# A change to a kernel

A Trainium2 kernel in Tile. Each change is traced through the code before it is run; then its result is given, and at the end why.

## The inputs

From the reference program:

~~~python
D_MODEL = 1024
BATCH = 1
SEQ = 512
DEPTH = 2
DEC_BATCH = 8
DEC_SEQ = 8
PAST_LEN = 256
PAGE_SIZE = 128
PLE_DIM = 256
D_FF = 4 * D_MODEL
RMS_EPS = 1e-6
ROPE_THETA = 10000.0
N_HEADS = 16
HEAD_DIM = D_MODEL // N_HEADS
KV_HEADS = 4
Q_PER_KV = N_HEADS // KV_HEADS
Q_DIM = N_HEADS * HEAD_DIM
KV_DIM = KV_HEADS * HEAD_DIM
N_BRANCH = 3
CMP_BLOCK = 32
CMP_HIDDEN = 4 * HEAD_DIM
SEL_BLOCK = 64
CMP_PER_SEL = SEL_BLOCK // CMP_BLOCK
TOP_N = 16
WINDOW = 512
Q_BLOCK = 128
NSA_IN = Q_DIM + 6 * KV_DIM + N_BRANCH * N_HEADS
FORCED_CUR = 3e4
FORCED_FIRST = 2e4
HG_EXPAND = 128
HG_HEADS = D_MODEL // HG_EXPAND
HG_DK = HG_EXPAND
HG_DV = D_MODEL // HG_HEADS
HG_CHUNK = 64
HG_IN = 4 * D_MODEL
N_ATTN_LAYERS = (DEPTH + 1) // 2
N_REC_LAYERS = DEPTH // 2
kernel_name = 'nsa_hgrn2_hybrid_step'
_first_inputs = setup_inputs
_narrow_inputs = setup_inputs
~~~

The reference program's inputs, by name, type and shape:

~~~text
x_prompt: float32 [1, 512, 1024]
x_sample: float32 [8, 8, 1024]
cache_nsa_kv: float32 [1, 20, 128, 4, 4, 64]
state_nsa_win: float32 [1, 8, 256, 2, 4, 64]
state_hgrn: float32 [1, 8, 8, 128, 128]
page_table: int32 [8, 2]
p_prompt: float32 [2, 1, 512, 256]
p_sample: float32 [2, 8, 8, 256]
norm_mix: float32 [2, 1024]
norm_mlp: float32 [2, 1024]
norm_ple: float32 [2, 1024]
norm_final: float32 [1024]
nsa_w_in: float32 [1, 1024, 2608]
nsa_cmp_pe: float32 [1, 2, 32, 64]
nsa_cmp_w1: float32 [1, 2, 32, 64, 256]
nsa_cmp_w2: float32 [1, 2, 256, 64]
nsa_w_out: float32 [1, 1024, 1024]
hg_w_in: float32 [1, 1024, 4096]
hg_lb_logits: float32 [1, 1024]
hg_norm: float32 [1, 128]
hg_w_out: float32 [1, 1024, 1024]
mlp_w1: float32 [2, 1024, 4096]
mlp_w2: float32 [2, 4096, 1024]
ple_w_proj: float32 [2, 256, 1024]
ple_w_gate: float32 [2, 1024, 1024]
~~~

## The kernel

This version passes the check below. Parts that the changes do not touch are left out, as marked.

~~~python
from contextlib import ExitStack
import numpy as np
import concourse.bass as bass
import concourse.tile as tile
from concourse import mybir
F32 = mybir.dt.float32
F32R = mybir.dt.float32r
BF = mybir.dt.bfloat16
I32 = mybir.dt.int32
AF = mybir.ActivationFunctionType
OP = mybir.AluOpType
AX = mybir.AxisListType
PSUM = bass.MemoryType.PSUM
DRAM = bass.MemoryType.DRAM
TP, DB, DT = 512, 8, 8
NT = TP + DB * DT
H2 = NT // 2
D, KT = 1024, 8
NH, HD, KVH, PER = 16, 64, 4, 4
PAST = 256
TOFF = (0, 128, 256, 384, 448)
EPS = 1e-6
NEG = -1e30
# ... lines 24 to 36 stand in the diff
    return np.ascontiguousarray(w.reshape(k // 128, 128, m // 128, 128).transpose(2, 1, 0, 3))
def shape_constants():
    f32 = np.float32
    half = HD // 2
    inv = (f32(10000.0) ** (-np.arange(half, dtype=f32) / f32(half))).astype(f32)
    pos = np.concatenate([np.arange(TP), np.tile(PAST + np.arange(DT), DB)]).astype(f32)
    ang = (inv[:, None] * pos[None, :]).astype(f32)
    cos, sin = np.cos(ang).astype(f32), np.sin(ang).astype(f32)
    c = np.tile(cos, (4, 1))
    s = np.concatenate([-sin, sin, -sin, sin], 0)
    p = np.arange(128)
    cols = {}
    cols["ident"] = np.eye(128, dtype=f32)
    cols["causal"] = np.where(p[None, :] > p[:, None], f32(NEG), f32(0))
    t = np.arange(TP).reshape(4, 128)
# ... lines 52 to 54 left out
    cols["cmul"] = vis.astype(f32).transpose(1, 0, 2).reshape(128, 64)
    cols["hmask"] = (p[:, None] // 16 == np.arange(4)[None, :]).astype(f32)
    cols["dadd"] = np.where(np.arange(DT)[None, :] > (p % DT)[:, None], f32(NEG), f32(0))
    sq = np.zeros((128, DB), f32)
    for b in range(DB):
        sq[64 + b * DT:64 + (b + 1) * DT, b] = 1
    cols["seq"] = sq
    off, parts, at = {}, [], 0
    for k, v in cols.items():
        off[k] = (at, v.shape[1])
# ... lines 65 to 71 stand in the diff
        z = (s_ // (2 * m) == t_ // (2 * m)) & ((s_ // m) % 2 == 0) & ((t_ < TP) | (p[:, None] >= 64))
        lv.append(z)
    lv = np.concatenate(lv, 1).astype(np.int32)
    return off, np.ascontiguousarray(np.concatenate(parts, 1)), np.ascontiguousarray(np.stack([c, s], 1)), lv
OFF, CONST, ROPE, LEVELS = shape_constants()
def host_in(i):
    i = {k: np.asarray(v) for k, v in i.items()}
    a = {}
    x = np.concatenate([i["x_prompt"].reshape(TP, D), i["x_sample"].reshape(DB * DT, D)], 0)
    a["x"] = x.T.reshape(KT, 128, NT).transpose(1, 0, 2)
    p = np.concatenate([i["p_prompt"].reshape(2, TP, 256), i["p_sample"].reshape(2, DB * DT, 256)], 1)
# ... lines 83 to 92 left out
    a["w_o"] = pack(i["nsa_w_out"][0])
# ... lines 94 to 124 left out
OUTS = {
    "y": (128, KT, NT), "o_kc": (128, 2, NT), "o_vc": (128, 2, NT), "o_ks": (128, 2, NT), "o_kw": (128, 2, NT),
    "o_v": (NT, 512), "o_wk": (DB, 128, 2, 256), "o_wv": (DB, 256, 256),
    "o_sp": (8, 128, 128), "o_ss": (8, 128, 1024),
}
def host_out(r):
# ... lines 131 to 135 left out
    wk = r["o_wk"].transpose(0, 3, 2, 1).reshape(DB, 256, KVH, HD)
    wv = r["o_wv"].reshape(DB, 256, KVH, HD)
    return (
        y[:TP].reshape(1, TP, D), y[TP:].reshape(DB, DT, D),
        kv[:TP].reshape(1, 1, TP, 4, KVH, HD), kv[TP:].reshape(1, DB, DT, 4, KVH, HD),
        wn[:TP].reshape(1, 1, TP, 2, KVH, HD), np.stack([wk, wv], 2)[None],
        r["o_sp"].reshape(1, 1, 8, 128, 128),
        r["o_ss"].reshape(8, 128, DB, 128).transpose(2, 0, 1, 3)[None],
    )
def program(tc, A, O):
    nc = tc.nc
    ctx = ExitStack()
    pool = lambda n, bufs, **k: ctx.enter_context(tc.tile_pool(name=n, bufs=bufs, **k, reuse_waits="tile"))
    cst = pool("cst", 1)
    wp = pool("wp", 3)
    tmp = pool("tmp", 4)
# ... lines 152 to 159 stand in the diff
    def pair():
        return psum["d"].tile([128, 2, 512], F32, name="d")
    def bank():
        return psum["s"].tile([128, 512], F32, name="s")
    dr = pool("dr", 1, space=DRAM)
    V, S, G, T = nc.vector, nc.scalar, nc.gpsimd, nc.tensor
    def store(out, src):
        return nc.sync.dma_start(out, src)
    def load(out, src):
        return nc.sync.dma_start(out, src)
    def split_hi(out, src, scale=None):
        S.activation(out, src, AF.Copy, **({} if scale is None else {"scale": scale}))
    def split_lo(out, src, hi, on=None):
        (on or V).tensor_tensor(out, src, hi.bitcast(F32), op=OP.subtract)
    def piece(src, shape=(8, 128), lo_on=None, keep=None):
        n = int(np.prod(shape))
        raw = wp.tile([128, WCOL], F32, name="wr", bufs=4)
        if keep:
            hi, lo = [keep[0].tile([128, n], F32R, name=f"{z}{keep[1]}") for z in ("kh", "kl")]
        else:
            hi = wp.tile([128, WCOL], F32R, name="wh")
            lo = wp.tile([128, WCOL], F32R, name="wl")
        rs = raw[:, :n]
        load(rs, src)
        split_hi(hi[:, :n], rs)
        (lo_on or V).tensor_tensor(lo[:, :n], rs, hi[:, :n].bitcast(F32), op=OP.subtract)
# ... lines 186 to 205 stand in the diff
        for z in gens:
            yield from z
    def late():
        if hold["late"]:
            hold["late"].pop(0)()
    def two(ap):
        return ap.rearrange("p (h n) -> p h n", h=2)
    xq = pool("xq", 1)
    def new_xres():
        return xq.tile([128, 5120], F32, name="X")[:, :KT * NT].rearrange("p (k n) -> p k n", k=KT)
    def xpool(name, side):
        es = ExitStack()
        return es, es.enter_context(tc.tile_pool(name=name, bufs=1, side=side, reuse_waits="tile"))
# ... lines 219 to 225 stand in the diff
    load(gains, A["gains"])
    load(X[:, 0], A["x"][:, 0])
    first = [piece(A["w_k"][0])]
    for k in range(1, KT):
        load(X[:, k], A["x"][:, k])
# ... lines 231 to 238 stand in the diff
    def newton_rsqrt(y, a, w, n=128):
        ti = small.tile([128, 8], I32, name="nwi")[:n]
        u = small.tile([128, 8], F32, name="nwu")[:n]
        V.tensor_scalar(ti[:, :w], a.bitcast(I32), 1, None, op0=OP.arith_shift_right)
        V.tensor_scalar(y.bitcast(I32), ti[:, :w], -1, MAGIC, op0=OP.mult, op1=OP.add)
        for _ in range(3):
            V.tensor_tensor(u[:, :w], y, y, op=OP.mult)
            V.scalar_tensor_tensor(u[:, :w], u[:, :w], -0.5, a, op0=OP.mult, op1=OP.mult)
            V.scalar_tensor_tensor(y, u[:, :w], 1.5, y, op0=OP.add, op1=OP.mult)
    def norm_parts(m, gi, xh, xl):
        X = hold["X"]
        g = gains[:, gi, m:m + 1]
        S.activation(xh[:, m], X[:, m], AF.Copy, scale=g)
        V.scalar_tensor_tensor(xl[:, m], X[:, m], g, xh[:, m].bitcast(F32), op0=OP.mult, op1=OP.subtract)
    def norm_square(m, on):
        X = hold["X"]
        if m == 0:
            hold["ssq"] = cst.tile([128, NT], F32, name="ssq")
            S.activation(hold["ssq"], X[:, m], AF.Square)
        else:
            sq = tmp.tile([128, NT], F32, name="t")
            S.activation(sq, X[:, m], AF.Square)
            on.tensor_tensor(hold["ssq"], hold["ssq"], sq, op=OP.add)
    def norm_tile(m, gi, xh, xl):
        norm_parts(m, gi, xh, xl)
        norm_square(m, G if m < 7 else V)
    def norm_sums():
        p = bank()
        ssq = hold["ssq"]
        for j, o in enumerate(TOFF):
            T.matmul(p[:, j:j + 1], ssq[:, o:o + 128], ones[:, :1], start=True, stop=True)
        a = small.tile([128, 8], F32, name="na")
        V.tensor_scalar(a[:, :5], p[:, :5], 1.0 / D, EPS, op0=OP.mult, op1=OP.add)
        newton_rsqrt(RT[:, :5], a[:, :5], 5)
    def norm_spread(whole=False):
        if whole:
            o = pair()
# ... lines 276 to 287 stand in the diff
        hold["late"] = [norm_sums, norm_spread]
    def new_x(p):
        return p.tile([128, KT, NT], F32R, name="xh"), p.tile([128, KT, NT], F32R, name="xl")
    xh, xl = new_x(p0)
    for m in range(KT):
        norm_parts(m, 0, xh, xl)
    load(con, A["const"])
    V.tensor_copy(identb, ident)
    first.append(piece(A["w_k"][1]))
    for m in range(KT):
# ... lines 298 to 319 stand in the diff
        es = nes
        npool = lambda n, bufs, e=es: e.enter_context(tc.tile_pool(name=n, bufs=bufs, side="right", reuse_waits="tile"))
        kk2 = at.tile([128, 2, 2, NT], F32, name="kk")
        kS, kW = kk2[:, :, 0], kk2[:, :, 1]
        vL = at.tile([128, 512], F32, name="vL")
        gate = at.tile([128, 5, 48], F32, name="gate")
        kcP = at.tile([128, 4, 128], F32, name="kcP")
        G.memset(kcP, 0.0)
        kcD = at.tile([128, 2, DB, 8], F32, name="kcD")
        vcS = at.tile([128, 4, 128], F32R, name="vcS")
        vR = dr.tile([DB, 24, 256], F32, name="vR")
        rope = at.tile([128, 2, NT], F32, name="rope")
        load(rope, A["rope"])
        npage = A["cache"].shape[0]
        pid = cst.tile([1, 16], I32, name="pid")
        load(pid, A["pages"])
        def page(i, lo, n):
            v = nc.sync.value_load(pid[0:1, i:i + 1], min_val=0, max_val=npage - 1)
            return A["cache"][bass.ds(v, 1)].rearrange("o p c -> (o p) c")[:, lo:lo + n]
        def rope_out(p, out, scale, on=V):
            sw = tmp.tile([128, NT], F32, name="t")
            t1 = tmp.tile([128, NT], F32, name="t")
            for q in range(4):
                o = q ^ 1
                S.activation(two(sw[q * 32:q * 32 + 32]), p[o * 32:o * 32 + 32], AF.Copy, scale=scale)
            V.scalar_tensor_tensor(two(t1), p, scale, two(rope[:, 0]), op0=OP.mult, op1=OP.mult)
            G.tensor_tensor(sw, sw, rope[:, 1], op=OP.mult)
# ... lines 347 to 367 left out
        def comp_h(kind, cd):
            src = (kC, vC)[kind]
            ci = wp.tile([128, WCOL], F32, name="wr", bufs=4)[:, :1024].rearrange("p (l n) -> p l n", l=16)
# ... lines 371 to 376 left out
            for q in range(4):
# ... lines 378 to 381 left out
                dst = lambda z: z[:, :, 64:320].rearrange("p l (i n) -> p l i n", i=16)
# ... lines 383 to 386 left out
                hi, lo = piece(A["w_c1"][kind, q], (4, 2, 128), lo_on=G)
# ... lines 388 to 400 left out
        def comp_k(cd):
# ... lines 402 to 405 left out
            for r in range(2):
                rows = slice(r * 64, r * 64 + 64)
# ... lines 408 to 436 left out
        for m, (out, name) in enumerate(outs):
            wait.append((k_proj(m), out, name, m % 2))
# ... lines 439 to 443 left out
            while wait and not hold["late"]:
                p, out, name, i = wait.pop(0)
# ... lines 446 to 455 left out
        def v_proj(c):
# ... lines 457 to 460 left out
            for n in (3, 3, 2):
                hi, lo = piece(A["w_v"][c, :, k0:k0 + n], (n, MCOL))
                for kk in range(n):
                    k = k0 + kk
                    for j, o in enumerate(TOFF):
                        sl = slice(o, o + 128)
# ... lines 467 to 471 left out
        def v_out(c, acc):
# ... lines 473 to 475 left out
            for j in range(5):
                r = RT[:, j:j + 1]
                if j < 4:
                    vt = tmp.tile([128, NT], F32, name="t")[:, :256]
                else:
                    vt = vL[:, c * 256:c * 256 + 256]
# ... lines 482 to 495 left out
        st = {}
        ON = [(V, G)[i] for i in ON_POOL]
        def q_steps(m):
            hi, lo = piece(A["w_q"][m], lo_on=G)
# ... lines 500 to 504 left out
        def run(gen):
            for _ in gen:
                pass
        def cmp_steps(g):
# ... lines 509 to 516 left out
            four = lambda z: z.rearrange("p (j h n) -> p j h n", j=4, h=4)
# ... lines 518 to 544 left out
        def decode_steps():
# ... lines 546 to 553 left out
            for b in range(DB):
                kk = wp.tile([128, WCOL], F32, name="dk", tag="wr", bufs=4)
                kw = kk[:, :528].rearrange("p (g n) -> p g n", g=2)
                ks = kk[:, 528:].rearrange("p (g n) -> p g n", g=2)
# ... lines 558 to 622 left out
            st["ol"] = p0.tile([128, KT, NT], F32R, name="ol", tag="xh")
# ... lines 624 to 627 left out
        def group_ops(g):
# ... lines 629 to 641 left out
            src = kk2[me, gp, :, :TP]
# ... lines 643 to 704 left out
        def values(g, j, br, E):
# ... lines 706 to 712 left out
            def pc(ph):
                T.matmul(acc, vcS[:, g], ph, start=False, stop=True)
                lo_ = tmp.tile([128, NT], F32, name="t")[:64, :512]
                S.activation(lo_, acc[64:], AF.Copy)
                for r in range(2):
                    V.tensor_tensor(qT[r * 64:r * 64 + 64, g * 2:g * 2 + 2, j * 128:j * 128 + 128],
                                    acc[:64].rearrange("p (a r q) -> p r a q", a=2, r=2)[:, r],
                                    lo_.rearrange("p (a r q) -> p r a q", a=2, r=2)[:, r], op=OP.add)
            for kt in range(j + 1):
                t = bank()
                for r in range(4):
                    T.transpose(t[:, r * 128:r * 128 + 128], E[:, r, kt * 128:kt * 128 + 128], ident)
                ph = pb.tile([128, 512], F32R, name="ph", bufs=PH_BUFS)
                pl = pb.tile([128, 512], F32R, name="pl", bufs=PH_BUFS)
                split_hi(ph, t)
                split_lo(pl, t, ph)
                products_of(lambda kt=kt, ph=ph, pl=pl: pv(kt, ph, pl), LAG)
                yield
            if br == 1:
                while ("pcT", g) not in st:
                    next(st["fill"])
                pm = tmp.tile([128, NT], F32, name="t")[:, :512]
                ph = pb.tile([128, 512], F32R, name="ph", bufs=PH_BUFS)
                G.tensor_tensor(pm[:64].rearrange("p (r q) -> p r q", r=4),
                                st["pcT", g][:, j, None, :].to_broadcast([64, 4, 128]),
                                hmask[:64, :, None].to_broadcast([64, 4, 128]), op=OP.mult)
                split_hi(ph[:64], pm[:64])
                G.tensor_tensor(ph[64:], pm[:64], ph[:64].bitcast(F32), op=OP.subtract)
                products_of(lambda: pc(ph), LAG)
                yield
# ... lines 743 to 749 stand in the diff
                for z in list(gens):
                    if next(z, z) is z:
                        gens.remove(z)
                st["due"] += rate
                while st["due"] >= 1:
                    st["due"] -= 1
                    next(st["fill"], None)
        for m in range(2):
            run(q_steps(m))
        st["ops", 0] = group_ops(0)
        for c in range(2):
            v_out(c, v_proj(c))
        store(O["o_v"][TP:], vL[64:])
# ... lines 763 to 767 left out
        gD = pb.tile([128, DB, 3], F32, name="gD", bufs=1)
        gsr = gs.rearrange("(b t) (h r) -> h t b r", b=DB, r=3)
        for h in range(NH):
            load(gD[h * 8:h * 8 + 8], gsr[h])
        banks(1, 6)
        EPLACE = {3: (0, 2048), 0: (4096, 4608), 2: (0, 1536), 1: (3072, 4096)}
        units = [(g, j, br) for g in range(4) for j in (3, 0, 2, 1) for br in range(2)]
        st["due"], st["pv"] = 0, []
        st["fill"] = chain_steps(cmp_steps(0), *[z for g in range(1, 4) for z in (q_steps(2 * g), q_steps(2 * g + 1), cmp_steps(g))],
                                 decode_steps(), first_out())
        Es = {}
        pend, plo, got = [], [], []
        st["parts"] = 0
        def parts():
            if ("q", 7) in st and "oh" not in st:
                st["oh"] = p0.tile([128, KT, NT], F32R, name="oh", tag="xl")
            while pend and "oh" in st:
                g = pend.pop(0)
                for k in (2 * g, 2 * g + 1):
                    split_hi(st["oh"][:, k, :TP], qT[:, k, :TP])
                plo.append(g)
            while plo and "ol" in st:
                g = plo.pop(0)
                st["parts"] += 1
                for k in (2 * g, 2 * g + 1):
                    ON[4 + (g == 3)].tensor_tensor(st["ol"][:, k, :TP], qT[:, k, :TP], st["oh"][:, k, :TP].bitcast(F32), op=OP.subtract)
        def start(i):
# ... lines 795 to 799 left out
            if (j, br) == (3, 0) and g:
                st["ops", g] = group_ops(g)
            return scores(i, g, j, br, st["ops", g])
        for _ in range(N0):
            next(st["fill"])
        weave([start(0)], RATE0)
        weave([start(1)], RATE0)
        for i, (g, j, br) in enumerate(units):
            weave([start(i + 2), values(g, j, br, Es.pop(i))], RATE[g])
            if (j, br) == (1, 1):
                pend.append(g)
                if g == 3:
                    products_of(None, 0)
# ... lines 813 to 818 stand in the diff
            load(hold["X"][:, k], A["x"][:, k])
        e1, p1 = xpool("x1", "left")
        add_out(A["w_o"], st["oh"], st["ol"], after(p1), got, (6, 7))
        es.close()
        return e1, p1
    def hgrn(after):
        es = ExitStack()
        hp = lambda n, bufs, e=es: e.enter_context(tc.tile_pool(name=n, bufs=bufs, side="right", reuse_waits="tile"))
        h1 = hp("h1", 1)
        h2e = ExitStack()
# ... lines 829 to 834 stand in the diff
            z = wp.tile([128, WCOL], I32, name="lraw", tag="wr", bufs=4)[:, :c1 - c0]
            load(z, A["levels"][:, c0:c1])
            V.tensor_copy(lev[:, c0:c1], z)
        hn = h1.tile([128, 1], F32, name="hn")
        load(hn, A["h_n"])
        seq = C("seq")
        lb = h1.tile([128, 4, 8], F32, name="lb")
        load(lb[:, 0], A["h_lb"][:, 0])
        V.tensor_tensor(lb[:, 1], lb[:, 0], lb[:, 0], op=OP.subtract)
        S.activation(lb[:, 1], lb[:, 1], AF.Exp)
        V.reciprocal(lb[:, 2], lb[:, 1])
        V.tensor_tensor(lb[:, 1], lb[:, 1], lb[:, 2], op=OP.mult)
        V.tensor_tensor(lb[:, 2], lb[:, 1], lb[:, 1], op=OP.subtract)
        V.tensor_scalar(lb[:, 3], lb[:, 2], -1.0, 1.0, op0=OP.mult, op1=OP.add)
        def values(c):
            w = [piece(A["h_i"][c, hf], (4, 256)) for hf in range(2)]
            cs = slice(c * 256, c * 256 + 256)
            for j, o in enumerate(TOFF):
                if j % 2 == 0:
                    z = pair()
                acc = z[:, j % 2, :256]
                for k in range(8):
                    hi, lo = [y[:, k % 4] for y in w[k // 4]]
                    sl = slice(o, o + 128)
                    T.matmul(acc, xh[:, k, sl], hi, start=k == 0, stop=False)
                    T.matmul(acc, xh[:, k, sl], lo, start=False, stop=False)
                    T.matmul(acc, xl[:, k, sl], hi, start=False, stop=k == 7)
                    if k % 2:
# ... lines 863 to 868 stand in the diff
            hi, lo = piece(src)
            o = pair()
            yield from dense_steps(hi, lo, xh, xl, (o[:, 0, :H2], o[:, 1, :H2]))
            late()
            got.append(o[:, :, :H2])
        def evac(p, name):
            t = h2.tile([128, NT], F32, name=name)
            V.tensor_tensor(two(t), p, two(R), op=OP.mult)
            return t
        def project(h):
            ps = []
# ... lines 880 to 889 stand in the diff
            f = h2.tile([128, NT], F32, name="f")
            S.activation(f, k, AF.Sigmoid)
# ... lines 892 to 898 stand in the diff
            yield from products(A["h_g"][h], ps)
            g = evac(ps[0], "g")
            sg = tmp.tile([128, NT], F32, name="t")
            S.activation(sg, g, AF.Sigmoid)
            V.scalar_tensor_tensor(g, g, hn, sg, op0=OP.mult, op1=OP.mult)
            gates[h] = g
            yield
        def out_parts(h, ks):
            if h == 0:
                hold["o"] = new_x(p2)
            oh, ol = hold["o"]
            for k in ks:
                split_hi(oh[:, k], oG[:, k])
                split_lo(ol[:, k], oG[:, k], oh[:, k])
            yield
        def out_sum(m, k0, k1):
            hi, lo = piece(A["h_o"][m, :, k0:k1], (k1 - k0, 128))
            oh, ol = hold["o"]
            o = pair()
            yield from dense_steps(hi, lo, oh[:, k0:k1], ol[:, k0:k1], (o[:, 0, :H2], o[:, 1, :H2]), nk=k1 - k0)
            X = hold["X"]
# ... lines 920 to 965 stand in the diff
                G.tensor_tensor(kv[:, :, 0], kv[:, :, 0], tv[:, :, 1:2].to_broadcast([128, w, m]), op=OP.mult)
                tn = h2.tile([128, w], F32, name=f"T{lvl}")
                V.tensor_tensor(tn, tv[:, :, 0], tv[:, :, 1], op=OP.mult)
                Tm = tn
                if m == 4:
                    T8 = tn
                if lvl < 6:
                    yield
            states[h] = q, k, S0, At, Tm, T8
            yield
        def outputs(h):
            hv = slice(h * 128, h * 128 + 128)
            q, k, S0, At, Tm, T8 = states.pop(h)
            p, pk = bank(), bank()
            for c in range(4):
                T.transpose(p[:, c * 128:c * 128 + 128], k[:, c * 128:c * 128 + 128], ident)
            T.transpose(pk[:, :128], k[:, 448:], ident)
            kT = h2.tile([128, 5, 128], F32, name="kT", bufs=1)
            S.activation(kT[:, :4], four(p), AF.Copy)
            S.activation(kT[:, 4], pk[:, :128], AF.Copy)
            U = bank()
            for c in range(4):
                T.matmul(U[:, c * 128:c * 128 + 128], kT[:, c], vt[:, c, hv], start=True, stop=True)
            St = h2.tile([128, 4, 128], F32, name="St", bufs=1)
            V.tensor_copy(St[:, 0], U[:, :128])
            for c in range(1, 4):
                V.scalar_tensor_tensor(St[:, c], St[:, c - 1], Tm[:, c:c + 1], U[:, c * 128:c * 128 + 128],
                                       op0=OP.mult, op1=OP.add)
            store(O["o_sp"][h], St[:, 3])
            vm = h2.tile([128, DB, 128], F32, name="vm", bufs=1)
# ... lines 996 to 1015 stand in the diff
                T.matmul(Ud, kT[:, 4], vm[:, 4 * x:4 * x + 4], start=True, stop=True)
                for y in range(4):
                    b = 4 * x + y
                    V.scalar_tensor_tensor(S0[:, b], S0[:, b], T8[:, 64 + b:65 + b], Ud[:, y * 128:y * 128 + 128],
                                           op0=OP.mult, op1=OP.add)
            store(O["o_ss"][h], S0.rearrange("p b v -> p (b v)"))
            yield
            ss = small.tile([128, 16], F32, name="ss")
            o = h2.tile([128, 5, 128], F32, name="o", bufs=1)
            src = [(128, po[:, c * 128:c * 128 + 128]) for c in range(4)] + [(64, pod[:64, :128])]
            for c, (r, z) in enumerate(src):
                S.activation(o[:r, c], z, AF.Square, accum_out=ss[:r, c:c + 1])
            V.memset(ss[64:, 4:5], 0.0)
            V.tensor_scalar(ss[:, :5], ss[:, :5], 1.0 / 128, EPS, op0=OP.mult, op1=OP.add)
            newton_rsqrt(ss[:, 8:13], ss[:, :5], 5)
            for c, (r, z) in enumerate(src):
                S.activation(o[:r, c], z, AF.Copy, scale=ss[:r, 8 + c:9 + c])
            yield
            p, pk = bank(), bank()
            for c in range(4):
                T.transpose(p[:, c * 128:c * 128 + 128], o[:, c], ident)
            T.transpose(pk[:, :64], o[:64, 4], ident[:64, :64])
            g = gates.pop(h)
            V.tensor_tensor(oG[:, h, :TP], p, g[:, :TP], op=OP.mult)
# ... lines 1040 to 1055 stand in the diff
        weave([levels(0)], chain_steps(values(0), project(1)), HFILL0)
        for h in range(8):
            fill = [out_gate(h)]
            if h < 6:
                fill.append(project(h + 2))
            if h in VAT:
                fill.append(values(VAT.index(h) + 1))
            if h == 6:
                fill += [out_gate(7), out_parts(0, range(6))] + [out_sum(m, 0, 6) for m in range(PM6)]
            if h == 7:
                fill = [out_parts(6, [6])] + [out_sum(m, 0, 7) for m in range(PM6, PM7)]
            weave([outputs(h), levels(h + 1)] if h < 7 else [outputs(7)], chain_steps(*fill), HFILL)
        for _ in out_parts(7, [7]):
# ... lines 1069 to 1075 stand in the diff
                pass
            late()
            f(m)
        es.close()
# ... lines 1080 to 1090 stand in the diff
                p = dense(hi, lo, xh, xl)
                r = tmp.tile([128, NT], F32, name="t")
                r2 = tmp.tile([128, NT], F32, name="t")
                S.activation(two(r), p, AF.Relu)
                S.activation(hh[:, m], r, AF.Square)
                G.tensor_tensor(r2, r, r, op=OP.mult)
                split_lo(hl[:, m], r2, hh[:, m])
        def down(c):
            for m in range(8):
                hi, lo = piece(A["w2"][l, c, m])
                p = dense(hi, lo, *hid[c])
                X = hold["X"]
                t = tmp.tile([128, NT], F32, name="t")
                V.tensor_tensor(two(t), p, two(R2), op=OP.mult)
                V.tensor_tensor(X[:, m], X[:, m], t, op=OP.add)
# ... lines 1106 to 1112 stand in the diff
                up(c + 1)
            down(c)
        es.close()
    def ple(l, after):
        es = ExitStack()
        q = es.enter_context(tc.tile_pool(name="ple", bufs=1, reuse_waits="tile"))
        pt = q.tile([128, 2, NT], F32, name="pt")
        load(pt, A["p"][l])
        ph = q.tile([128, 2, NT], F32R, name="pth")
        pl = q.tile([128, 2, NT], F32R, name="ptl")
        split_hi(ph, pt)
        split_lo(pl, pt, ph)
        def out(m, pr, p):
# ... lines 1126 to 1145 stand in the diff
        es.close()
# ... lines 1147 to 1153 stand in the diff
        ph = q.tile([128, 2, NT], F32R, name="pth")
        pl = q.tile([128, 2, NT], F32R, name="ptl")
        X, g6 = hold["X"], gains[:, 6]
        W3 = H2 // 3
        wg, wpr = {}, {}
        def half(w, k, o, xs, sl, end):
            T.matmul(o, w[0][:, k], xs[0][:, k, sl], start=k == 0, stop=False)
            T.matmul(o, w[0][:, k], xs[1][:, k, sl], start=False, stop=False)
            T.matmul(o, w[1][:, k], xs[0][:, k, sl], start=False, stop=end)
        def out(m, hf, p, pr, ssq):
            sl = slice(hf * H2, hf * H2 + H2)
            t = tmp.tile([128, NT], F32, name="t")[:, :H2]
            V.tensor_tensor(t, p, R[:, sl], op=OP.mult)
            S.activation(t, t, AF.Sigmoid)
            V.tensor_tensor(t, pr, t, op=OP.mult)
            V.tensor_tensor(X[:, m, sl], X[:, m, sl], t, op=OP.add)
            if m == 0:
                S.activation(ssq, X[:, m, sl], AF.Square)
            else:
                sq = tmp.tile([128, NT], F32, name="t")[:, :H2]
                S.activation(sq, X[:, m, sl], AF.Square)
                (G if m < 7 else V).tensor_tensor(ssq, ssq, sq, op=OP.add)
            S.activation(X[:, m, sl], X[:, m, sl], AF.Copy, scale=g6[:, m:m + 1])
        def final(hf, ssq):
            sl = slice(hf * H2, hf * H2 + H2)
            p, a = bank(), small.tile([128, 8], F32, name="na")
# ... lines 1180 to 1182 left out
            rt = small.tile([128, 8], F32, name="rt")
            newton_rsqrt(rt[:W3, :3], a[:W3, :3], 3, W3)
            o = bank()
            for j in range(3):
                dg = small.tile([128, 128], F32, name="dg")
# ... lines 1188 to 1195 left out
        for hf in range(2):
            ssq = q.tile([128, H2], F32, name=f"ssq{hf}")
            sl = slice(hf * H2, hf * H2 + H2)
            for m in range(8):
# ... lines 1200 to 1206 left out
                while wait and not hold["late"]:
                    z = wait.pop(0)
# ... lines 1209 to 1216 left out
                pr = bank()[:, :H2]
# ... lines 1218 to 1220 left out
                wait.append((m, hf, p, pr, ssq))
        out(*wait.pop())
# ... lines 1223 to 1235 left out
    xh, xl = nx[2]
    norm_end()
    mlp(0, after(4)(p1))
    xh, xl = nx[4]
# ... lines 1240 to 1243 left out
    xh, xl = nx[1]
# ... lines 1245 to 1247 left out
    xh, xl = nx[3]
    norm_end()
    mlp(1, after(5)(p3))
    xh, xl = nx[5]
# ... lines 1252 to 1256 left out
def kernel(**inputs):
# ... lines 1258 to 1261 left out
    A = {n: nc.dram_tensor(n, a.shape, mybir.dt.from_np(a.dtype), kind="ExternalInput").ap() for n, a in arrays.items()}
# ... lines 1263 to 1267 left out
~~~

## The check

Each version is built for the chip and then run in the instruction-level simulator with its race detector on. The run must end, and the outputs must be finite and agree with the reference within bounds. A version can fail by a data race, a semaphore race, a deadlock, NaN or inf, wrong values, a read of memory that it has not written, or a refusal by the build. The simulator fills memory that was never written with NaN and refuses most reads of bytes that still belong to an earlier tile. Tile gives a tile its slot at its first write; tiles of one tag take their slots in the order in which the code first writes them, while other ready work may be reordered; a deadlock over slots is found when the kernel is built. The race detector takes semaphore waits and drains, with what follows from them, as order. Queue order serves between TensorE's matmuls and transposes, except in the row-tile case below; on another engine it does not order a compute instruction's write after an earlier compute instruction's read, whatever the distance. It also counts as data races, when nothing orders them, two engines on one PSUM bank and 32-partition quadrant, reads included; two matmuls from different row tiles of one tiling mode into one bank and quadrant; and two Pool instructions in which different Q7 cores both read or both write the same 16 partitions, the cores being counted from each operand's start partition. A wait on an engine's compute instruction covers its earlier compute instructions. Most reads of SBUF or PSUM bytes last written under another tensor's name are refused, padding included.

## Change 1, to the kernel above

~~~diff
--- before.py
+++ after.py
@@ -24,13 +24,19 @@
 MCOL = 280
 CD_BUFS, PH_BUFS, WCOL = 2, 3, 1072
 RATE0, RATE = 0.5, (1, 0.6, 0.8, 2.5)
-HFILL0, HFILL = 6, 2
-VAT, PM6, PM7 = (1, 3, 5), 2, 5
-NARROW = 32
+HFILL0, HFILL = 4, 1.5
+NQD = 1
+Q3B = 1
+VAT, PM6, PM7 = (1, 3, 5), 6, 8
 LAG = 2
 ON_POOL = (0, 0, 0, 0, 1, 0)
 NV = (3, 2, 3, 2)
 N0 = 3
+NX = 2
+BK = 3, 2
+BL = 1, 6
+MID = 4
+DU = 0
 MAGIC = 0x5F3759DF
 def pack(w):
     k, m = w.shape
@@ -65,7 +71,7 @@
         parts.append(v.astype(f32))
         at += v.shape[1]
     lv = []
-    for i in range(7):
+    for i in range(5):
         m = 1 << i
         t_ = np.arange(NT if i < 3 else TP).reshape(-1, 2, m)[:, 1].reshape(1, -1)
         s_ = np.where(t_ < TP, p[:, None] + t_ // 128 * 128, p[:, None] - 64 + TP)
@@ -152,8 +158,11 @@
     small = pool("small", 2)
     psum = {}
     def banks(nd, ns):
+        if psum.get("n") == (nd, ns):
+            return
         if psum:
             psum.pop("es").close()
+        psum["n"] = nd, ns
         es = psum["es"] = ExitStack()
         psum["d"] = es.enter_context(tc.tile_pool(name="pd", bufs=nd, space=PSUM, reuse_waits="tile"))
         psum["s"] = es.enter_context(tc.tile_pool(name="ps", bufs=ns, space=PSUM, reuse_waits="tile"))
@@ -186,20 +195,23 @@
         pat = "p (a b) -> p a b" if len(shape) == 2 else "p (a b c) -> p a b c"
         kw = dict(zip("abc", shape))
         return hi[:, :n].rearrange(pat, **kw), lo[:, :n].rearrange(pat, **kw)
-    def dense_steps(hi, lo, xh, xl, out, nk=8, ks=None):
+    def dense_steps(hi, lo, xh, xl, out, nk=8, ks=None, pin=None):
         for k in ks or range(nk):
             for h in range(2):
                 sl = slice(h * H2, (h + 1) * H2)
-                T.matmul(out[h], hi[:, k], xh[:, k, sl], start=k == 0, stop=False)
+                z = T.matmul(out[h], hi[:, k], xh[:, k, sl], start=k == 0, stop=False)
+                if h == 0 and pin is not None and k == pin + 1:
+                    tc.keep_in_program_order(z)
                 T.matmul(out[h], hi[:, k], xl[:, k, sl], start=False, stop=False)
             for h in range(2):
                 sl = slice(h * H2, (h + 1) * H2)
                 T.matmul(out[h], lo[:, k], xh[:, k, sl], start=False, stop=k == nk - 1)
             yield
-    def dense(hi, lo, xh, xl):
+    def dense(hi, lo, xh, xl, mid=None):
         o = pair()
-        for _ in dense_steps(hi, lo, xh, xl, (o[:, 0, :H2], o[:, 1, :H2])):
-            pass
+        for k, _ in enumerate(dense_steps(hi, lo, xh, xl, (o[:, 0, :H2], o[:, 1, :H2]), pin=mid)):
+            if k == mid:
+                late()
         late()
         return o[:, :, :H2]
     def chain_steps(*gens):
@@ -219,7 +231,7 @@
     e0, p0 = xpool("x0", "right")
     nes = ExitStack()
     at, qp = [nes.enter_context(tc.tile_pool(name=n, bufs=1, side="right", reuse_waits="tile")) for n in ("at", "qp")]
-    banks(3, 2)
+    banks(*BK)
     hold = {"X": new_xres(), "late": []}
     X = hold["X"]
     gains = cst.tile([128, 7, KT], F32, name="gains")
@@ -231,8 +243,11 @@
     con = cst.tile([128, CONST.shape[1]], F32, name="con")
     C = lambda n: con[:, OFF[n][0]:OFF[n][0] + OFF[n][1]]
     ident = C("ident")
-    ones = cst.tile([128, 128], F32, name="ones")
-    V.memset(ones, 1.0)
+    onesr = cst.tile([128, 128], F32R, name="onesr")
+    z = tmp.tile([128, NT], F32, name="t")[:, :128]
+    G.memset(z, 1.0)
+    G.tensor_copy(onesr, z)
+    ones = onesr.bitcast(F32)
     identb = cst.tile([128, 128], BF, name="identb")
     R = cst.tile([128, NT], F32, name="R")
     RT = cst.tile([128, 8], F32, name="RT")
@@ -276,12 +291,17 @@
             o, o2 = o[:, 0], o[:, 1]
         else:
             o, o2 = bank(), bank()
-        dg = tmp.tile([128, NT], F32, name="t")
-        V.tensor_tensor(dg[:, :TP].rearrange("p (j n) -> p j n", j=4), ident[:, None, :].to_broadcast([128, 4, 128]),
-                        RT[:, :4, None].to_broadcast([128, 4, 128]), op=OP.mult)
-        V.tensor_scalar(dg[:, TP:], ident[:, 64:], RT[:, 4:5], None, op0=OP.mult)
-        T.matmul(o, ones, dg[:, :TP], start=True, stop=True)
-        T.matmul(o2[:, :64], ones, dg[:, TP:], start=True, stop=True)
+        rt = [small.tile([128, 8], F32R, name=f"rt{i}") for i in range(2)]
+        V.tensor_copy(rt[0][:, :5], RT[:, :5])
+        V.tensor_tensor(rt[1][:, :5], RT[:, :5], rt[0][:, :5].bitcast(F32), op=OP.subtract)
+        for i in range(2):
+            on, z = (V, G)[i], rt[i].bitcast(F32)
+            dg = tmp.tile([128, NT], F32R, name="t")
+            on.tensor_tensor(dg[:, :TP].rearrange("p (j n) -> p j n", j=4), ident[:, None, :].to_broadcast([128, 4, 128]),
+                             z[:, :4, None].to_broadcast([128, 4, 128]), op=OP.mult)
+            on.tensor_tensor(dg[:, TP:], ident[:, 64:], z[:, 4:5].to_broadcast([128, 64]), op=OP.mult)
+            T.matmul(o, onesr, dg[:, :TP], start=i == 0, stop=i == 1)
+            T.matmul(o2[:, :64], onesr, dg[:, TP:], start=i == 0, stop=i == 1)
         S.activation(R[:, :TP], o, AF.Copy)
         S.activation(R[:, TP:], o2[:, :64], AF.Copy)
     def norm_end():
@@ -298,22 +318,30 @@
         norm_square(m, G if m % 3 == 1 else V)
     norm_end()
     hold["late"].insert(0, lambda: None)
-    def out_steps(src, oh, ol, n, ks, got):
-        for m in range(n):
-            hi, lo = piece(src[m])
-            o = pair()
-            got.append((hi, lo, o))
-            yield from dense_steps(hi, lo, oh, ol, (o[:, 0, :H2], o[:, 1, :H2]), ks=ks)
+    def out_steps(src, oh, ol, ks, got, single=False):
+        hi, lo = piece(src[len(got)])
+        if single:
+            o = [bank()[:, :H2] for _ in range(2)]
+        else:
+            z = pair()
+            o = z[:, 0, :H2], z[:, 1, :H2]
+        got.append((hi, lo, o, None if single else z[:, :, :H2]))
+        yield from dense_steps(hi, lo, oh, ol, o, ks=ks)
     def add_out(src, oh, ol, after, got=(), ks=None):
         def add(m, p):
             X = hold["X"]
-            V.tensor_tensor(two(X[:, m]), two(X[:, m]), p, op=OP.add)
+            if isinstance(p, list):
+                for h in range(2):
+                    x = X[:, m, h * H2:h * H2 + H2]
+                    V.tensor_tensor(x, x, p[h], op=OP.add)
+            else:
+                V.tensor_tensor(two(X[:, m]), two(X[:, m]), p, op=OP.add)
             after(m)
-        for m, (hi, lo, o) in enumerate(got):
-            for _ in dense_steps(hi, lo, oh, ol, (o[:, 0, :H2], o[:, 1, :H2]), ks=ks):
+        for m, (hi, lo, o, p) in enumerate(got):
+            for _ in dense_steps(hi, lo, oh, ol, o, ks=ks):
                 pass
-            add(m, o[:, :, :H2])
-        banks(3, 2)
+            add(m, o if p is None else p)
+        banks(*BK)
         for m in range(len(got), 8):
             add(m, dense(*piece(src[m]), oh, ol))
     def nsa(after):
@@ -743,7 +771,7 @@
         def first_out():
             while st["parts"] < 3:
                 yield
-            yield from out_steps(A["w_o"], st["oh"], st["ol"], 1, range(6), got)
+            yield from out_steps(A["w_o"], st["oh"], st["ol"], range(6), got)
         def weave(gens, rate):
             gens = list(gens)
             while gens:
@@ -813,6 +841,8 @@
             if not pend or pend[0] < g or g == 3:
                 parts()
         run(st["fill"])
+        for _ in range(NX):
+            run(out_steps(A["w_o"], st["oh"], st["ol"], range(6), got, True))
         pe_.close()
         hold["X"] = new_xres()
         for k in range(KT):
@@ -829,6 +859,9 @@
         h2 = hp("h2", 2, h2e)
         vt = h1.tile([128, 5, 1024], F32, name="vt")
         oG = h1.tile([128, 8, NT], F32, name="oG")
+        qds = [h1.tile([128, DB * 72], F32, name=f"qd{i}") for i in range(NQD)]
+        for z in qds:
+            G.memset(z, 0.0)
         nl = LEVELS.shape[1]
         lev = h1.tile([128, nl], mybir.dt.uint8, name="lev")
         for c0, c1 in ((0, WCOL), (WCOL, nl)):
@@ -863,6 +896,8 @@
                         yield
                 S.activation(vt[:, j, cs], acc, AF.Copy, scale=RT[:, j:j + 1])
             yield
+        def pairs(z):
+            return z.rearrange("p (a b) -> p a b", b=2)
         def four(z):
             return z.rearrange("p (c n) -> p c n", c=4)
         def products(src, got):
@@ -880,10 +915,11 @@
             yield from products(A["h_q"][h], ps)
             if h == 0:
                 yield from products(A["h_f"][h], ps)
-            q = evac(ps[0], "q")
-            sg = tmp.tile([128, NT], F32, name="t")
+            q, sg = [tmp.tile([128, NT], F32, name="t") for _ in range(2)]
+            V.tensor_tensor(two(q), ps[0], two(R), op=OP.mult)
             S.activation(sg, q, AF.Sigmoid)
-            V.scalar_tensor_tensor(q, q, 128.0 ** -0.5, sg, op0=OP.mult, op1=OP.mult)
+            q3 = h2.tile([128, 3, H2], F32, name="q3", bufs=Q3B)
+            V.scalar_tensor_tensor(q3[:, :2].rearrange("p b a -> p a b"), pairs(q), 128.0 ** -0.5, pairs(sg), op0=OP.mult, op1=OP.mult)
             if h:
                 yield from products(A["h_f"][h], ps)
             k = evac(ps[1], "k")
@@ -892,7 +928,7 @@
             S.activation(k, k, AF.Sigmoid, scale=-1.0)
             V.tensor_scalar(f, f, lb[:, 3, h:h + 1], lb[:, 2, h:h + 1], op0=OP.mult, op1=OP.add)
             V.tensor_scalar(k, k, lb[:, 3, h:h + 1], None, op0=OP.mult)
-            heads[h] = q, k, f
+            heads[h] = q3, k, f
             yield
         def out_gate(h):
             ps = []
@@ -920,46 +956,53 @@
             V.tensor_tensor(two(X[:, m]), two(X[:, m]), o[:, :, :H2], op=OP.add)
             yield
         def levels(h):
-            q, k, f = heads.pop(h)
+            q3, k, f = heads.pop(h)
             S0 = h2.tile([128, DB, 128], F32, name="S0")
             load(S0.rearrange("p b v -> p (b v)"), A["h_s"][h])
             At = h2.tile([128, NT], F32, name="At")
-            qk = tmp.tile([128, NT], F32, name="t")
-            G.tensor_tensor(qk, q, k, op=OP.mult)
-            qf = h2.tile([128, NT], F32, name="qf")
-            V.tensor_tensor(qf, q, f, op=OP.mult)
-            q = qf
-            dp = bank()
-            for j, o in enumerate(TOFF):
-                T.matmul(dp[:, j:j + 1], qk[:, o:o + 128], ones[:, :1], start=True, stop=True)
-            dg = small.tile([128, 8], F32, name="dq")
-            V.tensor_copy(dg[:, :5], dp[:, :5])
-            V.tensor_tensor(four(At[:, :TP]), ident[:, None, :].to_broadcast([128, 4, 128]),
-                            dg[:, :4, None].to_broadcast([128, 4, 128]), op=OP.mult)
-            V.tensor_scalar(At[:, TP:], ident[:, 64:], dg[:, 4:5], None, op0=OP.mult)
-            yield
-            Tm, at = f, 0
+            q = h2.tile([128, NT], F32, name="qf")
+            V.tensor_tensor(pairs(q), q3[:, :2].rearrange("p b a -> p a b"), pairs(f), op=OP.mult)
+            S.activation(q3[:, 2], pairs(q)[:, :, 1], AF.Copy)
+            z = [bank(), bank()]
+            for c in range(5):
+                r, n = (slice(0, 128), 64) if c < 4 else (slice(64, 128), 32)
+                out = z[c // 2 - c // 4][r, (c % 2 + c // 4 * 2) * 192:][:, :3 * n].rearrange("p (x a) -> p x a", x=3)
+                T.matmul(out, k[:, c * 128:c * 128 + 2 * n], q3[:, :, c * 64:c * 64 + n], start=True, stop=True)
+            at = 0
+            for r, p, o, nc_, n in ((slice(0, 128), z[0], 0, 2, 64), (slice(0, 128), z[1], 256, 2, 64), (slice(64, 128), z[1][:, 384:], TP, 1, 32)):
+                src = p[r, :nc_ * 3 * n].rearrange("p (c x a) -> p c x a", c=nc_, x=3)
+                dst = At[r, o:o + nc_ * 2 * n].rearrange("p (c a x) -> p c x a", c=nc_, x=2)
+                i = ident[r, 128 - 2 * n:].rearrange("p (a x) -> p x a", x=2)[:, None]
+                V.tensor_tensor(dst, src[:, :, :2], i.to_broadcast([r.stop - r.start, nc_, 2, n]), op=OP.mult)
+                V.copy_predicated(dst[:, :, 1], lev[r, at:at + nc_ * n].rearrange("p (c a) -> p c a", c=nc_), src[:, :, 2])
+                at += nc_ * n
+            yield
+            Tm = f
             for lvl in range(7):
                 m = 1 << lvl
                 n = NT if lvl < 3 else TP
                 w = n // (2 * m)
                 blk = lambda z: z.rearrange("p (a b m) -> p a b m", b=2, m=m)
                 run = lambda z: z.rearrange("p (a m) -> p a m", m=m)
-                p = bank()
-                if m < NARROW:
-                    rows = [slice(0, 128)]
-                    for o in range(0, n, 128):
-                        T.matmul(p[:, o // 2:o // 2 + 64 if o < TP else n // 2], k[:, min(o, 448):min(o, 448) + 128],
-                                 blk(q[:, o:min(o + 128, n)])[:, :, 1], start=True, stop=True)
-                else:
+                if lvl:
+                    p = bank()
+                if 0 < lvl < 5:
+                    parts = [(slice(0, 128), 0, TP), (slice(64, 128), TP, n)][:1 + (n > TP)]
+                    for r, a, b in parts:
+                        for o in range(a, b, 128):
+                            e = min(o + 128, b)
+                            T.matmul(p[r, o // 2:e // 2], k[:, o:e], blk(q[:, o:e])[:, :, 1], start=True, stop=True)
+                    for r, a, b in parts:
+                        V.copy_predicated(blk(At[r, a:b])[:, :, 1], run(lev[r, at + a // 2:at + b // 2]), run(p[r, a // 2:b // 2]))
+                    at += n // 2
+                elif lvl:
                     rows = [slice(i, i + m) for i in range(0, 128, 2 * m)]
                     for o in range(0, n, 128):
                         for x in rows:
-                            T.matmul(p[x, o // 2:o // 2 + 64], k[:, o + x.start:o + x.stop],
-                                     blk(q[:, o:o + 128])[:, :, 1], start=True, stop=True)
-                for x in rows:
-                    V.copy_predicated(blk(At[x, :n])[:, :, 1], run(lev[x, at:at + n // 2]), run(p[x, :n // 2]))
-                at += n // 2
+                            z = o + x.start
+                            T.matmul(p[x, z // 2:z // 2 + m], k[:, z:z + m], q[:, z + m:z + 2 * m], start=True, stop=True)
+                    for x in rows:
+                        V.tensor_copy(four(At[x, :TP])[:, :, x.start + m:x.start + 2 * m], four(p[x, :256])[:, :, x.start // 2:x.start // 2 + m])
                 qv, kv = blk(q[:, :n]), blk(k[:, :n])
                 tv = Tm[:, :2 * w].rearrange("p (a b) -> p a b", b=2)
                 V.tensor_tensor(qv[:, :, 1], qv[:, :, 1], tv[:, :, 0:1].to_broadcast([128, w, m]), op=OP.mult)
@@ -996,20 +1039,17 @@
             G.tensor_tensor(vm, vt[:, 4, None, hv].to_broadcast([128, DB, 128]),
                             seq[:, :, None].to_broadcast([128, DB, 128]), op=OP.mult)
             yield
-            pq = bank()
-            for b in range(DB):
-                T.matmul(pq[:, b * 8:b * 8 + 8], S0[:, b], q[:, TP + b * 8:TP + b * 8 + 8], start=True, stop=True)
-            oq = h2.tile([128, 64], F32, name="oq", bufs=1)
-            S.activation(oq, pq[:, :64], AF.Copy)
-            yield
             po, pod = bank(), bank()
             for c in range(4):
                 o = po[:, c * 128:c * 128 + 128]
                 T.matmul(o, At[:, c * 128:c * 128 + 128], vt[:, c, hv], start=True, stop=c == 0)
                 if c:
                     T.matmul(o, q[:, c * 128:c * 128 + 128], St[:, c - 1], start=False, stop=True)
-            T.matmul(pod[:64, :128], At[:, TP:], vt[:, 4, hv], start=True, stop=False)
-            T.matmul(pod[:64, :128], oq, ident, start=False, stop=True)
+            T.matmul(pod[:64, :128], At[64:, TP:], vt[64:, 4, hv], start=True, stop=False)
+            qd = qds[h % len(qds)]
+            S.activation(qd.rearrange("p (b x) -> p b x", x=72)[:, :, :8], q[:, TP:].rearrange("p (b t) -> p b t", b=DB), AF.Copy)
+            for b in range(DB):
+                T.matmul(pod[:64, :128], qd[:, b * 64:b * 64 + 64], S0[:, b], start=False, stop=b == DB - 1)
             yield
             for x in range(2):
                 Ud = bank()
@@ -1040,16 +1080,20 @@
             V.tensor_tensor(oG[:, h, TP:], pk[:, :64], g[:, TP:], op=OP.mult)
             yield
         def weave(gens, fill, rate):
-            gens = list(gens)
+            gens, due = list(gens), 0
             while gens:
                 for z in list(gens):
                     if next(z, z) is z:
                         gens.remove(z)
-                for _ in range(rate):
-                    next(fill, None)
+                    due += rate
+                    while due >= 1:
+                        due -= 1
+                        next(fill, None)
             for _ in fill:
                 pass
         heads, states, gates = {}, {}, {}
+        for _ in range(DU):
+            pair()
         for _ in project(0):
             pass
         banks(2, 4)
@@ -1069,7 +1113,7 @@
             pass
         h2e.close()
         e3, p3 = xpool("x3", "left")
-        banks(3, 2)
+        banks(*BK)
         f = after(p3)
         for m in range(8):
             for _ in out_sum(m, 6 if m < PM6 else 7 if m < PM7 else 0, 8):
@@ -1080,11 +1124,11 @@
         return e3, p3
     def mlp(l, after):
         es = ExitStack()
-        hp = es.enter_context(tc.tile_pool(name="hid", bufs=2, reuse_waits="tile"))
+        hp = [es.enter_context(tc.tile_pool(name=f"hid{i}", bufs=1, reuse_waits="tile")) for i in range(2)]
         hid = {}
         def up(c):
-            hh = hp.tile([128, 8, NT], F32R, name="hh")
-            hl = hp.tile([128, 8, NT], F32R, name="hl")
+            hh = hp[c % 2].tile([128, 8, NT], F32R, name="hh")
+            hl = hp[c % 2].tile([128, 8, NT], F32R, name="hl")
             hid[c] = hh, hl
             for m in range(8):
                 hi, lo = piece(A["w1"][l, c * 8 + m], lo_on=G if c == 0 and m == 0 else V)
@@ -1106,7 +1150,7 @@
                 if c == 3:
                     after(m)
         up(0)
-        R2 = hp.tile([128, NT], F32, name="R2", bufs=1)
+        R2 = hp[1].tile([128, NT], F32, name="R2")
         S.activation(R2, R, AF.Square)
         for c in range(4):
             if c < 3:
@@ -1126,20 +1170,21 @@
             t = tmp.tile([128, NT], F32, name="t")
             V.tensor_tensor(two(t), p, two(R), op=OP.mult)
             S.activation(t, t, AF.Sigmoid)
-            V.tensor_tensor(two(t), pr, two(t), op=OP.mult)
+            for h in range(2):
+                x = t[:, h * H2:h * H2 + H2]
+                V.tensor_tensor(x, pr[h], x, op=OP.mult)
             X = hold["X"]
             V.tensor_tensor(X[:, m], X[:, m], t, op=OP.add)
             after(m)
         last = None
         for m in range(8):
-            p = dense(*piece(A["p_g"][l, m]), xh, xl)
+            p = dense(*piece(A["p_g"][l, m]), xh, xl, MID if m == 1 else None)
             if last is not None:
                 out(*last)
             if m % 4 == 0:
                 wh, wl = piece(A["p_p"][l, m // 4], (4, 2, 128))
-            z = pair()
-            pr = z[:, :, :H2]
-            for _ in dense_steps(wh[:, m % 4], wl[:, m % 4], ph, pl, (pr[:, 0], pr[:, 1]), 2):
+            pr = [bank()[:, :H2] for _ in range(2)]
+            for _ in dense_steps(wh[:, m % 4], wl[:, m % 4], ph, pl, pr, 2):
                 pass
             last = m, pr, p
         out(*last)
@@ -1147,7 +1192,7 @@
     def last_ple(l):
         es = ExitStack()
         q = es.enter_context(tc.tile_pool(name="ple", bufs=1, reuse_waits="tile"))
-        banks(1, 6)
+        banks(*BL)
         hold["late"][1] = lambda: norm_spread(True)
         pt = q.tile([128, 2, NT], F32, name="pt")
         load(pt, A["p"][l])
~~~

### Trace

1. Hunks in order.
   - Constants: HFILL0 4, HFILL 1.5, PM6/PM7 6/8, new NQD, Q3B, NX, `BK = 3, 2`, `BL = 1, 6`, `MID = 4`, DU 0; NARROW gone.
   - LEVELS: 5 masks instead of 7.
   - `banks`: early return when the split is unchanged.
   - `dense_steps`/`dense`: a `pin`, and a `late()` in mid-product.
   - `ones` becomes a view of F32R `onesr`.
   - `norm_spread`: F32R hi/lo diagonals, two accumulating matmuls per bank.
   - `out_steps`/`add_out`: one m per call, optionally on two "s" banks.
   - `hgrn`: `qd` tiles, `q3` (1 buffer), new first step of `levels`, plain copies at levels 5 and 6, `qd` products in place of `pq`/`oq`, fractional weave rate.
   - `mlp`: pools hid0 and hid1 in place of one pool of two.
   - `ple`: `pr` moves from a pair to two "s" banks, and m = 1 gets MID.
   - `last_ple`: BL, the old (1, 6).

2. Masks. Columns are 3*288 + 2*256 = 1376, loaded as 1072 + 304. The first step of `levels` consumes 128+128+32 = 288 and leaves `at` at 288. Level 1 then reads lev[:, 288:544], and lev[64:, 544:576] for decode. The indices agree with level 0 covering t//2 over NT.

3. First product in `levels`. For c = 0, 1 `z[0]` takes columns 0:192 and 192:384. For c = 2, 3 `z[1]` takes the same columns. For c = 4 the index is 2-1 = 1, offset 384, width 96, rows 64:128, so it ends at 480 of 512. The moving operand is q3[:, :, 256:288], the last 32 pairs. Every matmul is a complete `start=True, stop=True` group, so cleared bits do no harm. The first V operation writes the diagonal and zeros, and `copy_predicated` then fills odd columns from the qf plane. For decode `ident[r, 64:]` on rows 64: is the right diagonal.

4. Is At[:64, TP:] now unwritten and read? The only printed reader of that column range in `outputs` is `At[64:, TP:]` with `vt[64:, 4, hv]`. Rows 0:64 are not read there, so no NaN arises.

5. Levels 5 and 6 have no mask. For m = 32, x = 64:96, o = 0: z = 64, p[64:96, 32:64] receives k[:, 64:96] against q[:, 96:128]. The copy goes to At columns 96:128 of each block. Every s in x lies in the first half and every t in the second, so the dropped mask was all ones there. For m = 64: rows 0:64, columns 64:128. Values agree.

6. `pod` mixes a K=64 matmul at rows 64: with K=128 matmuls in one bank and quadrants. Is that a row-tile conflict? The rule counts different row tiles of one tiling mode; 64-row and 128-row operands are different modes, and TensorE order serves. For `qd`, slice b*64 : b*64+64 holds block b at 8b : 8b+8. Block b+1 begins at 8b+72, past 64, and block b-1 ends at 8b-64, at most 0 for b ≤ 7. The rest is zero from `G.memset(z, 0.0)`. The product adds q_b against S0[b] only in rows t of b. S0 is updated later in the code, with tracked dependencies.

7. `q3` with one buffer: project(h+2) writes it in the fill. levels(h+1) reads it in its first step, which the weave runs after a single out_gate step. `out_gate` needs a whole dense product first, so the reads come earlier in the code. No slot cycle. The "s" banks in the head weave: with four, `po` and `pod` hold two while Ud, Ud and the level banks turn over on the other two. Slots come from a free pool, so this runs.

8. Space in `hgrn`'s own pools: `q` (2*2304) and `oq` (256) go, `q3` (3456) and `qd` (2304) come, the masks shrink by 512: +384 bytes. hid0 plus hid1 equals the old hid. Growth is small.

9. `norm_spread`: `rt[0]` rounds, `rt[1]` holds the remainder, and both `dg` tiles are fully written (512 + 64) before their matmuls. `o` and `o2` are different banks, opened at i = 0 and closed at i = 1. The Pool operands are all in SBUF. `ones[:, :1]` reads a tile written by `G.tensor_copy(onesr, z)` under the same tensor. Sound, but in the default form it takes `bank(), bank()`.

10. Bank demand in `ple`. At entry the split is that of `banks(*BK)`, left by `hgrn` or `nsa`: 3 pairs and 2 single banks; `mlp` prints no `banks` call. `norm_end` leaves `hold["late"] = [norm_sums, norm_spread]`. The call before ple(0) is in left-out lines, but `last_ple` indexes `hold["late"][1]` at its entry, which shows the same protocol.
    - m = 0: `dense` writes pair P0, then `late()` runs `norm_sums`: one "s" bank, freed once V has read it. Then `pr = [bank()[:, :H2] for _ in range(2)]` is written by `dense_steps`. Both "s" slots now hold pr(0). `last = 0, pr, p`.
    - m = 1: `dense(..., MID)` writes P1. After k = 4 it calls `late()`, which is `norm_spread`: `o, o2 = bank(), bank()`, and both are written by T.matmul. Both tiles need an "s" slot, with none free.
    - Who frees pr(0)? Only `out(0)`: `V.tensor_tensor(x, pr[h], x, op=OP.mult)`, called after `dense` of m = 1.

11. Could `out(0)` proceed without the spread? It begins with `V.tensor_tensor(two(t), p, two(R), op=OP.mult)`. This R is the one written by `S.activation(R[:, :TP], o, AF.Copy)`, earlier in the code. So pr(0)'s release waits for the sigmoid of t, t waits for R, R waits for `o`, and `o` waits for a slot that pr(0) holds. Reordering ready work cannot help, because every edge is a data or slot edge. Even without MID, the trailing `late()` precedes `out(0)` and the cycle stands.

12. Was the old form free of it? There `z = pair()` held pr: P0, z0 and P1 used all three pairs, while the two "s" banks were free for `norm_spread`. The move to "s" banks needs more than two of them, and `BK = 3, 2` gives two. The third pair now sits unused.

13. Remaining places. `out_steps` with `single` runs under (1, 6): 1 pair plus 2*2 single banks, leaving 2. `add_out` evacuates `got` before changing the split. `last_ple` keeps (1, 6) and spreads through a pair. These hold.

14. Forecast. The `levels`, `qd` and norm arithmetic hold up. The slot cycle in ple(0) lies on every schedule and is met when the kernel is built, before any value can be compared. The residual doubt is the left-out lines around the ple(0) call.

Verdict before the run: it deadlocks (chance of passing: 5 in 100).

### Result

The version deadlocked.

~~~text
DeadlockException: Deadlock detected!
Tile s_9565 (needed by I-9574, InstMatmult from kernel.py::303) is waiting for a slot of tag 's' (without tag= or offset=, a tile's tag is its name) of pool 'ps' (bufs=2); all of that tag's slots are held by s_9514, s_9515.
Tile wh_9788 (needed by I-9791, InstActivation from kernel.py::180) is waiting for a slot of tag 'wh' (without tag= or offset=, a tile's tag is its name) of pool 'wp' (bufs=3); all of that tag's slots are held by wh_9509, wh_9529, wh_9708.
Tile d_9713 (needed by I-9714, InstMatmult from kernel.py::202) is waiting for a slot of tag 'd' (without tag= or offset=, a tile's tag is its name) of pool 'pd' (bufs=3); all of that tag's slots are held by d_9438, d_9534, d_9633.
Tile wr_10033 (needed by I-10036, InstDMACopy from kernel.py::178) is waiting for a slot of tag 'wr' (without tag= or offset=, a tile's tag is its name) of pool 'wp' (bufs=4); all of that tag's slots are held by wr_9787, wr_9853, wr_9873, wr_9953.
If the tiles on a line above must be live at the same time, raise bufs= for their tag or give some of them another tag.
  line 1309, in kernel: with tile.TileContext(nc, schedule_with_timeline_sim=True) as tc:
~~~

## Trying a fix

Step 10 found it: s_9514 and s_9515 are likely `pr` of m = 0, and s_9565 is a bank of `norm_spread`, both on the two "s" slots. One repair is to have four "s" slots there. `banks(2, 4)` inside `ple` supplies them and leaves three pairs to the other users of `BK`.

~~~diff
--- before.py
+++ after.py
@@ -1159,4 +1159,5 @@
         es.close()
     def ple(l, after):
+        banks(2, 4)
         es = ExitStack()
         q = es.enter_context(tc.tile_pool(name="ple", bufs=1, reuse_waits="tile"))
~~~

Two `pr` banks and the two of `norm_spread` now fit four slots. `ple` holds at most two pairs, as `out` of m - 1 follows the dense of m. `project(0)` then runs on two pairs, its q and f products, with its spread on free single banks. Two pairs plus four banks still make eight. The main doubt is the `hgrn` rewrite, which this deadlock may have hidden. Chance of passing: 77 in 100.

The patched version passed the check.

The pass confirms that four "s" slots end the cycle. Step 8's space and the `hgrn` rewrite passed with it, though no run tested either alone, and the patched version was not run on a chip. The patch cures the fault and keeps the change whole, giving up the third pair in `ple`. "leaves three pairs to the other users of `BK`" is too wide: `project(0)`, as the forecast says, likely gets two. That order of calls rests on left-out lines.

## Why change 1 failed

A tile takes its slot at its first write and waits while all slots of its tag are held, as the check and the message state. The readers that would free the held slots must therefore not all depend on a tile still waiting for one of those slots. Before the change, `z = pair()` kept `pr` among three pairs, so both "s" banks were free for `norm_spread`.

On a chip. The build stops while the instructions are being ordered, so no program exists and nothing reaches a chip.

The trace in hindsight. The forecast was right, and steps 10 and 11 decided it.

Step 12 is false in "The third pair now sits unused": the message lists all three 'd' slots held, likely by the products of m = 0, 1 and 2. Its count of the tiles, two of `pr` and two of `norm_spread` against two slots, matches the code; no run tried three slots.

Step 10 inferred the state at the `ple(0)` call, which lies in left-out lines. The deadlock, and the pass once `ple` had four single banks, bear it out. Step 13's account of `last_ple` also leans on left-out lines, but the patched version keeps `BL` unchanged and passes. Step 11's claim that the cycle stands without `MID` follows from the trailing `late()` before `out(*last)`; it was not run.

To carry over. When a change moves a held tile from one tag to another, count every tile of the new tag live until that result's reader runs, including those taken by a deferred call such as `late()`, and check whether that reader depends on the deferred call.
